# A change to a kernel

A Trainium2 kernel in Tile. Each change is traced through the code before it is run; then its result is given, and at the end why.

## The inputs

From the reference program:

~~~python
D_MODEL = 2048
BATCH = 1
SEQ = 512
DEPTH = 2
DEC_BATCH = 1
DEC_SEQ = 64
PAST_LEN = 128
CHUNK = 64
N_MIXERS = 2
N_A_LAYERS = (DEPTH + 1) // 2
N_B_LAYERS = DEPTH // 2
EPS = 1e-6
NEG_INF = -1e30
A_HEADS = 16
A_HEAD_DIM = D_MODEL // A_HEADS
A_WIDTH = A_HEADS * A_HEAD_DIM
A_LEFT_CHUNKS = 8
A_WINDOW = A_LEFT_CHUNKS * CHUNK
A_BAND = A_WINDOW + CHUNK
REL_CLIP = 128
A_SCALE = A_HEAD_DIM ** -0.5
B_HEADS = 16
B_NOPE = 128
B_ROPE = 64
B_V = 128
B_QK = B_NOPE + B_ROPE
B_Q_RANK = D_MODEL // 4
B_KV_RANK = 512
B_WIDTH = B_HEADS * B_V
B_IN = B_Q_RANK + B_KV_RANK + B_ROPE + B_WIDTH
B_SCALE = B_QK ** -0.5
ROPE_THETA = 10000.0
Q_BLOCK = 128
kernel_name = 'hybrid_chunkband_mla_streaming_step'
_drawn_inputs = setup_inputs
def setup_inputs(seed: int = 0) -> dict:
    key = jax.random.key(seed)
    ks = jax.random.split(key, 26)
    f32 = jnp.float32
    def nrm(k, shape, scale):
        return jax.random.normal(k, shape, f32) * scale
    def gain(k, shape):
        return 1.0 + 0.01 * jax.random.normal(k, shape, f32)
    a_cache = min(A_WINDOW, PAST_LEN)
    na, nb = N_A_LAYERS, N_B_LAYERS
    return {
        'x_prompt': nrm(ks[0], (BATCH, SEQ, D_MODEL), 1.0),
        'x_sample': nrm(ks[1], (DEC_BATCH, DEC_SEQ, D_MODEL), 1.0),
        'cache_a_k': nrm(ks[2], (na, DEC_BATCH, a_cache, A_HEADS, A_HEAD_DIM), 1.0),
        'cache_a_v': nrm(ks[3], (na, DEC_BATCH, a_cache, A_HEADS, A_HEAD_DIM), 1.0),
        'cache_b_ckv': nrm(ks[4], (nb, DEC_BATCH, PAST_LEN, B_KV_RANK), 1.0),
        'cache_b_krope': nrm(ks[5], (nb, DEC_BATCH, PAST_LEN, B_ROPE), 1.0),
        'a_ln': gain(ks[6], (na, D_MODEL)),
        'w_a_in': nrm(ks[7], (na, D_MODEL, 4 * A_WIDTH), D_MODEL ** -0.5),
        'a_q_norm': gain(ks[8], (na, A_HEAD_DIM)),
        'a_k_norm': gain(ks[9], (na, A_HEAD_DIM)),
        'a_rel_bias': nrm(ks[10], (na, A_HEADS, 2 * REL_CLIP + 1), 0.2),
        'w_a_out': nrm(ks[11], (na, A_WIDTH, D_MODEL), A_WIDTH ** -0.5),
        'b_ln': gain(ks[12], (nb, D_MODEL)),
        'w_b_in': nrm(ks[13], (nb, D_MODEL, B_IN), D_MODEL ** -0.5),
        'b_q_a_norm': gain(ks[14], (nb, B_Q_RANK)),
        'w_b_uq': nrm(ks[15], (nb, B_Q_RANK, B_HEADS * B_QK), B_Q_RANK ** -0.5),
        'b_kv_a_norm': gain(ks[16], (nb, B_KV_RANK)),
        'w_b_uk': nrm(ks[17], (nb, B_KV_RANK, B_HEADS * B_NOPE), B_KV_RANK ** -0.5),
        'w_b_uv': nrm(ks[18], (nb, B_KV_RANK, B_HEADS * B_V), B_KV_RANK ** -0.5),
        'b_q_nope_norm': gain(ks[19], (nb, B_NOPE)),
        'b_k_nope_norm': gain(ks[20], (nb, B_NOPE)),
        'b_q_rope_norm': gain(ks[21], (nb, B_ROPE)),
        'b_k_rope_norm': gain(ks[22], (nb, B_ROPE)),
        'w_b_out': nrm(ks[23], (nb, B_WIDTH, D_MODEL), B_WIDTH ** -0.5),
    }
def setup_inputs(seed=0):
    import zlib
    import numpy as np
    out = dict(_drawn_inputs(seed))
    spreads = {}
    factors = {'a_ln': 5.536,
     'a_q_norm': 8.0,
     'a_k_norm': 5.043,
     'a_rel_bias': 4.244,
     'b_ln': 5.72,
     'b_q_a_norm': 8.0,
     'b_kv_a_norm': 5.603,
     'b_q_nope_norm': 8.0,
     'b_k_nope_norm': 8.0,
     'b_q_rope_norm': 8.0,
     'b_k_rope_norm': 6.953,
     'cache_a_k': 8.0,
     'cache_a_v': 8.0}
    for name, (base, spread) in spreads.items():
        noise = np.random.default_rng([zlib.crc32(name.encode()), seed]).standard_normal(out[name].shape)
        drawn = base * np.exp(spread * noise) if base else spread * noise
        out[name] = __import__('jax').numpy.asarray(drawn.astype(out[name].dtype))
    for name, factor in factors.items():
        out[name] = (out[name] * factor).astype(out[name].dtype)
    return out
~~~

## The kernel

This version passes the check below. Parts that the changes do not touch are left out, as marked.

~~~python
import numpy as np
import concourse.bass as bass
import concourse.tile as tile
from concourse import mybir
F32 = mybir.dt.float32
F32R = mybir.dt.float32r
AF = mybir.ActivationFunctionType
ALU = mybir.AluOpType
P = 128
D = 2048
KT = 16
NS = 64
NP = 512
N = NS + NP
NC = 128
NK = NC + N
PK = NC + NS
H = 16
EPS = 1e-6
BIG = 1e30
HUGE = 3e38
A_SCALE = 128 ** -0.5
B_SCALE = 192 ** -0.5
WH = 512
G_LNA, G_LNB, G_CQ, G_CKV, G_AQ, G_AK, G_QN, G_KN, G_QR, G_KR = 0, 16, 32, 36, 40, 41, 42, 43, 44, 45
N_G = 46
class Order:
    def __init__(self, slots):
        self.now = 0.0
        self.free = {t: [0.0] * n for t, n in slots.items()}
        self.streams = []
        self.count = 0
    def spawn(self, rank, gen):
        self.streams.append([rank, self.count, gen, 0.0])
        self.count += 1
        self.streams.sort(key=lambda s: s[:2])
    def ready_at(self, w):
        if w is None:
            return 0.0
        if isinstance(w, str):
            return min(self.free[w])
        if callable(w):
            return 0.0 if w() else None
        return w
# ... lines 45 to 57 left out
    def take(self, tag):
        f = self.free[tag]
        f[f.index(min(f))] = float("inf")
    def give(self, tag, after):
        f = self.free[tag]
        f[f.index(float("inf"))] = self.now + after
class Weights:
    def __init__(self, load, parts, ahead):
        self.load, self.parts, self.ahead = load, list(parts), ahead
        self.next, self.got = 0, []
    def prefetch(self, n):
        while len(self.got) < n and self.next < len(self.parts):
            self.got.append(self.load(*self.parts[self.next]))
            self.next += 1
    def get(self, ahead=None):
        self.prefetch((self.ahead if ahead is None else ahead) + 1)
        return self.got.pop(0)
def build(tc, xT, wa_in, wa_out, wb_in, wuq, wuk, wuqr, wuv, wb_out, kcT, vc, ckvcT, krcT, gains, rtab,
          ident, cosT, sinT, yT, kT, vT, ckvT, krT):
    nc = tc.nc
    nc.scalar.preload_act_table_set("natural_log_exp_and_others")
    with tc.manual_schedule(engines={mybir.EngineType.PE}):
        encoder(tc, xT, wa_in, wa_out, wb_in, wuq, wuk, wuqr, wuv, wb_out, kcT, vc, ckvcT, krcT, gains, rtab,
                ident, cosT, sinT, yT, kT, vT, ckvT, krT)
def encoder(tc, xT, wa_in, wa_out, wb_in, wuq, wuk, wuqr, wuv, wb_out, kcT, vc, ckvcT, krcT, gains, rtab,
            ident, cosT, sinT, yT, kT, vT, ckvT, krT):
    nc = tc.nc
    ACT = nc.scalar
    V = nc.vector
    od_ = Order({"mm": 2, "st": 1, "x": 2})
    def pool(name, bufs=1, side="left", space=None):
        kw = dict(name=name, bufs=bufs)
        if space is None:
            kw["side"] = side
            kw["reuse_waits"] = "tile"
        else:
            kw["space"] = space
        g = tc.tile_pool(**kw)
        return g, g.__enter__()
    def close(g):
        g.__exit__(None, None, None)
    g_d, dram = pool("dram", space=bass.MemoryType.DRAM)
    g_p, psum = pool("psum", space=bass.MemoryType.PSUM)
    g_c, cp = pool("const")
    g_w, wp = pool("weights")
    x1d = dram.tile([D, N], F32, name="x1d")
    od = dram.tile([D, N], F32, name="od")
    qrd = dram.tile([D, N], F32, name="qrd")
    qd = dram.tile([D, N], F32, name="qd")
    def ps_of(tag, name):
        od_.take(tag)
        if tag == "x":
            return psum.tile([P, 512], F32, tag="x", bufs=2, name=name)
        return psum.tile([P, 2, 512], F32, tag=tag, bufs=2 if tag == "mm" else 1, name=name)
    def two(ap):
        return ap.rearrange("p (c n) -> p c n", c=2)
    def matmul(out, lhs, rhs, start, stop, **kw):
        n = rhs.shape[-1]
        if rhs.dtype == F32R:
            od_.now += (n / 2.4 + 3) / 1e3 if n >= 256 else 0.213
        else:
            od_.now += 4 * (n / 2.4 + 2) / 1e3
        nc.tensor.matmul(out, lhs, rhs, start=start, stop=stop, **kw)
    def transpose(out, in_):
        od_.now += 0.109 * in_.shape[-1] / P
        nc.tensor.transpose(out=out, in_=in_, identity=idt)
    idt = cp.tile([P, P], F32, name="idt")
    gn = cp.tile([P, N_G], F32, name="gn")
    nc.gpsimd.dma_start(gn, gains)
    nc.gpsimd.dma_start(idt, ident)
    ones = cp.tile([P, P], F32R, name="ones")
    V.memset(ones.bitcast(F32), 1.0)
    blk = cp.tile([P, P], F32R, name="blk")
    V.memset(blk.bitcast(F32), 0.0)
    V.memset(blk[0:64, 0:64].bitcast(F32), 1.0)
    V.memset(blk[64:128, 64:128].bitcast(F32), 1.0)
    gs = cp.tile([P, 8], F32, name="gs")
    epst = cp.tile([P, 1], F32, name="epst")
    V.memset(epst, EPS)
    onet = cp.tile([P, 1], F32, name="onet")
    V.memset(onet, 1.0)
    def gain(col, to, factor):
        V.tensor_scalar_mul(gs[:, to:to + 1], gn[:, col:col + 1], factor)
        return gs[:, to:to + 1]
    gaq = gain(G_AQ, 0, A_SCALE / 256)
    gak = gain(G_AK, 1, -1.0 / 256)
    gqn = gain(G_QN, 2, B_SCALE / 256)
    gkn = gain(G_KN, 3, -1.0 / 256)
    gqr = gain(G_QR, 4, B_SCALE / 128)
    gkr = gain(G_KR, 5, -1.0 / 128)
    gkva = cp.tile([P, 4], F32, name="gkva")
    V.tensor_scalar_mul(gkva, gn[:, G_CKV:G_CKV + 4], -1.0 / 1024)
    gcq = cp.tile([P, 4], F32, name="gcq")
    V.tensor_scalar_mul(gcq, gn[:, G_CQ:G_CQ + 4], -1.0 / 1024)
    def split(src, hi, lo):
        ACT.copy(hi, src)
        V.tensor_tensor(out=lo, in0=src, in1=hi.bitcast(F32), op=ALU.subtract)
    def split_g(src, col, hi, lo):
        ACT.activation(hi, src, AF.Identity, scale=col)
        V.scalar_tensor_tensor(out=lo, in0=src, scalar=col, in1=hi.bitcast(F32),
                               op0=ALU.mult, op1=ALU.subtract)
    def wload(src, name):
        raw = wp.tile([P, WH], F32, tag="wraw", bufs=WRAW, name=name + "r")
        hi = wp.tile([P, WH], F32R, tag="whi", bufs=WHL, name=name + "h")
        lo = wp.tile([P, WH], F32R, tag="wlo", bufs=WHL, name=name + "l")
        nc.sync.dma_start(raw if len(src.shape) == 2 else raw.rearrange("p (w n) -> p w n", w=src.shape[1]), src)
        split(raw, hi, lo)
        return hi, lo
    def parts_of(w2d, tiles, name, n=4):
        for m in tiles:
            for part in range(n):
                yield w2d[m * P:(m + 1) * P, part * WH:(part + 1) * WH], f"{name}{m}_{part}"
    def mm3(out, lhs, rhs, first, last):
        for j, (a, b) in enumerate(((0, 0), (0, 1), (1, 0))):
            for c in range(len(out)):
                matmul(out[c], lhs[a], rhs[c][b], start=first and j == 0, stop=last and j == 2)
    def proj(ps, ws, xs, width, nkt=KT):
        hh = width // 2
        for kt in range(nkt):
            if kt % 4 == 0:
                hi, lo = ws.get()
            s = slice(kt % 4 * P, kt % 4 * P + P)
            mm3([ps[:, c, :hh] for c in range(2)], (hi[:, s], lo[:, s]),
                [[x[:, c * hh:(c + 1) * hh] for x in xs[kt]] for c in range(2)], kt == 0, kt == nkt - 1)
            yield None
    def two_first(parts):
        parts = list(parts)
        return [parts[j // 2 + j % 2 * 4] for j in range(8)] + parts[8:]
    def both(pss, name, ws, xs, before):
        for m in range(2):
            yield "mm"
            pss.append(ps_of("mm", f"{name}{m}"))
        gens = [proj(ps, ws, xs, N) for ps in pss]
        for kt in range(KT):
            yield from before(kt)
            for g in gens[:1] if kt >= KT - 2 else gens:
                next(g)
                yield None
        yield from gens[1]
    def beside(gen, other, n):
        for j, w in enumerate(gen):
            yield w
            if j % n == 0:
                next(other, None)
    def block_operands(o, o2, pool, name):
        L, R = slice(0, 288), slice(288, 576)
        X = {1: [], 2: [], 3: [], 4: [], 5: [], 6: [], 7: []}
        for j in range(8):
            X[1].append([x[:, L] for x in o2[j]])
            X[2].append([x[:, L] for x in o2[j + 8]])
            X[3].append([x[:, R] for x in o2[j + 8]])
        def put(p, j, src):
            if p == 4:
                hi, lo = [x[:, R] for x in o2[j]]
            else:
                hi = pool.tile([P, 288], F32R, tag="T", bufs=48, name=f"{name}T{p}h{j}")
                lo = pool.tile([P, 288], F32R, tag="T", bufs=48, name=f"{name}T{p}l{j}")
            split(src, hi, lo)
            X[p].append((hi, lo))
        def less(out, a, b):
            V.tensor_tensor(out=out, in0=a, in1=b, op=ALU.subtract)
        def neither(out, a, b):
            V.scalar_tensor_tensor(out=out, in0=a, scalar=-1.0, in1=b, op0=ALU.mult, op1=ALU.subtract)
        def form():
            for j in range(8):
                a, b = o(j)
                less(a[:, L], a[:, L], a[:, R])
                put(5, j, a[:, L])
                less(a[:, R], b[:, R], a[:, R])
                put(7, j, a[:, R])
                neither(b[:, R], b[:, R], a[:, L])
                put(6, j, b[:, R])
                neither(b[:, L], b[:, L], b[:, R])
                late.append(b[:, L])
                yield None
        def last():
            for j in range(8):
                put(4, j, late[j])
        late = []
        return X, form(), last
    SEQ = 5, 1, 2, 6, 4, 7, 3
    def block_weights(w2d, pairs, raw_tile, sum_tile, name):
        def loads():
            for m1, m2 in pairs:
                S = {}
                def block(i, k, c):
                    m, part = (m1, m2)[i - 1], 2 * k - 2 + c
                    return w2d[m * P:(m + 1) * P, part * WH:(part + 1) * WH]
                def add(t, src):
                    nc.gpsimd.dma_start(t, src, accum_op=ALU.add)
                for p in SEQ:
                    for c in range(2):
                        n_ = f"{name}{m1}p{p}{c}"
                        if p == 5:
                            t = S[c] = sum_tile(n_)
                        elif p in (6, 3):
                            t = S[c]
                        else:
                            t = raw_tile(n_)
                        if p in (1, 7):
                            nc.sync.dma_start(t, block(1, 1, c))
                        elif p == 2:
                            nc.sync.dma_start(t, block(1, 2, c))
                        elif p == 4:
                            nc.sync.dma_start(t, block(2, 2, c))
                        elif p == 5:
                            nc.sync.dma_start(t, block(2, 1, c))
                        if p == 5:
                            add(t, block(2, 2, c))
                        elif p == 6:
                            add(t, block(1, 1, c))
                        elif p == 3:
                            add(t, block(1, 2, c))
                        elif p == 7:
                            add(t, block(2, 1, c))
                        yield t, n_
        raws = Ahead(loads(), LOADS)
        for _ in range(14 * len(pairs)):
            src, n_ = raws.get()
            hi = wp.tile([P, WH], F32R, tag="whi", bufs=WHL, name=n_ + "h")
            lo = wp.tile([P, WH], F32R, tag="wlo", bufs=WHL, name=n_ + "l")
            split(src, hi, lo)
            yield hi, lo
    class Ahead:
        def __init__(self, gen, n):
            self.gen, self.n, self.got = gen, n, []
        def fill(self, n):
            while len(self.got) < n:
                x = next(self.gen, None)
                if x is None:
                    break
                self.got.append(x)
        def get(self):
            self.fill(self.n + 1)
            return self.got.pop(0)
    def block_pairs(w2d, X, pairs, raw_tile, sum_tile, residual, out_tile, done, name):
        L, R = slice(0, 288), slice(288, 576)
        ws = Ahead(block_weights(w2d, pairs, raw_tile, sum_tile, name), WHL - 2)
        for m1, m2 in pairs:
            n_ = f"{name}{m1}"
            x1, x2 = residual(m1), residual(m2)
            y1, y2 = out_tile(m1), out_tile(m2)
            for p in SEQ:
                if p == 1:
                    yield "mm"
                    a = ps_of("mm", n_ + "a")[:, 0, :288]
                elif p in (5, 2, 4):
                    yield "x"
                    b = ps_of("x", f"{n_}p{p}")[:, :288]
                if p == 5:
                    c5 = b
                ps = a if p in (1, 6, 7) else c5 if p in (5, 3) else b
                for c in range(2):
                    hi, lo = ws.get()
                    for j in range(4):
                        s = slice(j * P, (j + 1) * P)
                        xh, xl = X[p][4 * c + j]
                        ends = c == 1 and j == 3
                        begins = p not in (6, 7, 3) and c == 0 and j == 0
                        matmul(ps, hi[:, s], xh, begins, False, skip_group_check=True)
                        matmul(ps, hi[:, s], xl, False, False, skip_group_check=True)
                        matmul(ps, lo[:, s], xh, False, ends, skip_group_check=True)
                        yield None
                with tc.high_priority():
                    if p == 7:
                        V.tensor_tensor(out=two(y2), in0=two(y2), in1=ps[:, None, :].to_broadcast((P, 2, 288)),
                                        op=ALU.subtract)
                    else:
                        y, h_, add, op = {5: (y2, R, x2, ALU.subtract), 1: (y1, L, x1, ALU.add),
                                          2: (y1, L, y1, ALU.add), 6: (y1, R, x1, ALU.add),
                                          4: (y2, L, x2, ALU.subtract), 3: (y1, R, y1, ALU.add)}[p]
                        V.tensor_tensor(out=y[:, h_], in0=add[:, h_], in1=ps, op=op)
                if p == 7:
                    od_.give("mm", L_M)
                elif p in (2, 4, 3):
                    od_.give("x", L_M)
            done(m1, y1)
            done(m2, y2)
    def square_sum(acc, src, tp, w, first, name):
        if first:
            ACT.activation(acc, src, AF.Square)
            return
        sq = tp("s1", F32, name + "sq")[:, :w]
        ACT.activation(sq, src, AF.Square)
        V.tensor_tensor(out=acc, in0=acc, in1=sq, op=ALU.add)
    def col_sums(sq, tp, w, ones_ap, name, wait=2.0):
        s2 = tp("s2", F32R, name + "s2")[:, :w]
        s3 = tp("s3", F32R, name + "s3")[:, :w]
        split(sq, s2, s3)
        h = w // 2
        yield od_.now + wait
        yield "st"
        st = ps_of("st", name + "st")
        for j, s in enumerate((s2, s3)):
            for c in range(2):
                matmul(st[:, c, :h], ones_ap, s[:, c * h:(c + 1) * h], start=j == 0, stop=j == 1)
        return st, sq, s2
    def halves(src, tp, w, name):
        a = tp("s1", F32, name + "sq")[:, :w]
        b = tp("s3", F32, name + "s3")[:, :w]
        s = tp("s2", F32R, name + "s2")[:, :w]
        ACT.activation(a[:64, :], src[:64, :], AF.Square)
        ACT.activation(b[:64, :], src[64:, :], AF.Square)
        V.tensor_tensor(out=a[:64, :], in0=a[:64, :], in1=b[:64, :], op=ALU.add)
        ACT.copy(s[:64, :], a[:64, :])
        V.tensor_tensor(out=s[64:, :], in0=a[:64, :], in1=s[:64, :].bitcast(F32), op=ALU.subtract)
        h = w // 2
        yield od_.now + L_HA
        yield "st"
        st = ps_of("st", name + "st")
        for c in range(2):
            matmul(st[:, c, :h], ones, s[:, c * h:(c + 1) * h], start=True, stop=True)
        return st, a, s
    def squares(src, tp, w, ones_ap, name):
        sq = tp("s1", F32, name + "sq")[:, :w]
        ACT.activation(sq, src, AF.Square)
        return (yield from col_sums(sq, tp, w, ones_ap, name, L_SQ))
# ... lines 375 to 396 left out
    def scaled(raw, col, z):
        V.scalar_tensor_tensor(out=raw, in0=raw, scalar=col, in1=z, op0=ALU.mult, op1=ALU.mult)
    def raw_of(ps, tp, w, name):
        raw = tp("raw", F32, name)[:, :w]
        ACT.copy(two(raw), ps[:, :, :w // 2])
        od_.give("mm", L_M)
        return raw
    def gate(ps, rs, dst, tp, name):
        V.tensor_tensor(out=two(dst), in0=ps, in1=two(rs), op=ALU.mult)
        u = tp("s1", F32, name + "u")[:, :N]
        ACT.activation(u, dst, AF.Abs)
        ACT.activation(u, u, AF.Exp, scale=-1.0)
        ACT.activation(u, u, AF.Ln, bias=onet[:, 0:1])
        V.scalar_tensor_tensor(out=u, in0=dst, scalar=0.0, in1=u, op0=ALU.min, op1=ALU.subtract)
        ACT.activation(u, u, AF.Exp)
        V.tensor_tensor(out=dst, in0=dst, in1=u, op=ALU.mult)
    def softmax(s_ps, w, nb, pp, name):
        pr = pp.tile([P, 512], F32, tag="P", bufs=2, name=name + "P")[:, :w]
        sm = pp.tile([P, 4], F32, tag="sm", bufs=4, name=name + "sm")
        V.tensor_tensor_reduce(out=pr, in0=s_ps, in1=nb, op0=ALU.add, op1=ALU.min, scale=1.0,
                               scalar=HUGE, accum_out=sm[:, 0:1])
        od_.give("x", L_X)
        ACT.activation(pr, pr, AF.Exp, bias=sm[:, 0:1], scale=-1.0, accum_out=sm[:, 1:2])
        V.reciprocal(sm[:, 2:3], sm[:, 1:2])
        V.tensor_scalar_mul(pr, pr, sm[:, 2:3])
        return pr
    def attention(score, scored, tailing, nb, nbs, pt, late, pp, name):
# ... lines 424 to 437 left out
        def t_tile(i):
# ... lines 439 to 441 left out
            if i < 0:
                transpose(tps[:, :P], pr[i][:, :P])
                transpose(tps[:NS, P:2 * P], pr[i][:, P:PK])
                pts = pp.tile([P, 2 * NS], F32, tag="pts", bufs=1, name=name + "pts")
# ... lines 446 to 489 left out
    def make_pt(pp):
        pt = []
        for x in "hl":
            t = pp.tile([P, 13, P], F32R, name="pt" + x)
            V.memset(t[:, 11, :].bitcast(F32), 0.0)
            pt.append(t)
        return pt
    g_t1, t1 = pool("t1")
    g_o, op_ = pool("oa")
    g_at, ap_ = pool("atta", side="right")
    def tpa(tag, dt, name):
        return ap_.tile([P, N], dt, tag=tag, bufs={"acc": 1, "s1": S1A, "s2": S2A, "s3": S3A, "raw": 3}.get(tag, 2), name=name)
# ... lines 502 to 506 left out
    def load_x(kt):
        x = op_.tile([P, N], F32, tag="o", bufs=16, name=f"x{kt}")
        xs.append(x)
        nc.sync.dma_start(x, xT[kt * P:(kt + 1) * P, :])
        hi = t1.tile([P, N], F32R, tag="hl", bufs=32, name=f"hh{kt}")
        lo = t1.tile([P, N], F32R, tag="hl", bufs=32, name=f"hl{kt}")
        split_g(x, gn[:, G_LNA + kt:G_LNA + kt + 1], hi, lo)
        h.append((hi, lo))
# ... lines 515 to 517 left out
    EX = ap_.tile([P, N], F32, name="EX")
    rs = ap_.tile([P, N], F32, name="rs")
    ptA = make_pt(ap_)
    nbA = []
    for i in range(2):
        t = ap_.tile([P, 512], F32, name=f"nbA{i}")
# ... lines 524 to 527 left out
    def stats_a(acc):
        st = yield from col_sums(acc, tpa, N, ones, "lna", L_LN)
        z = rnorm(st, D, N, keep=EX)
        V.tensor_scalar_mul(rs, z, -0.5 / D)
        state["ln"] = od_.now + L_RS
    def head_a(hd):
        n_ = f"a{hd}"
        got = {}
        def qk_chain(which, ps):
            col = gak if which else gaq
            raw = raw_of(ps, tpa, N, f"{n_}raw{which}")
            if which:
                kc = ap_.tile([P, NC], F32, tag="kc", bufs=2, name=n_ + "kc")
                nc.sync.dma_start(kc, kcT[hd * P:(hd + 1) * P, :])
            yield lambda: state["ln"]
            st = yield from halves(raw, tpa, N, f"{n_}{which}")
# ... lines 544 to 547 left out
            if which == 0:
                hi = ap_.tile([P, N], F32R, tag="qh", bufs=1, name=n_ + "qh")
                lo = ap_.tile([P, N], F32R, tag="ql", bufs=1, name=n_ + "ql")
                split(raw, hi, lo)
            else:
                nc.gpsimd.dma_start(kT[hd * P:(hd + 1) * P, :], raw)
                hi = ap_.tile([P, NK], F32R, tag="kh", bufs=1, name=n_ + "kh")
                lo = ap_.tile([P, NK], F32R, tag="kl", bufs=1, name=n_ + "kl")
# ... lines 556 to 559 left out
        def v_chain(pss, tag):
            yield lambda: state["ln"]
            vt = tpa("raw", F32, n_ + "vt")
            for j, ps in enumerate(pss):
# ... lines 564 to 566 left out
                od_.give(tag, L_M)
            nc.gpsimd.dma_start(vT[hd * P:(hd + 1) * P, :], vt)
            vs = ap_.tile([P, 2, P], F32, tag="vs", bufs=2, name=n_ + "vs")
            nc.sync.dma_start(vs[:, 0, :], vc[hd * P:(hd + 1) * P, :])
            yield max(od_.now, state["ln"]) + 2.0
            yield "x"
            tps = ps_of("x", n_ + "vts")
            transpose(tps[:NS, :P], vt[:, :NS])
            V.tensor_copy(vs[:NS, 1, :], tps[:NS, :P])
            od_.give("x", L_X)
            yield "x"
            tps = ps_of("x", n_ + "vtp")
            for i in range(4):
                transpose(tps[:, i * P:(i + 1) * P], vt[:, NS + i * P:NS + (i + 1) * P])
            vh = ap_.tile([P, 512], F32R, tag="vh", bufs=1, name=n_ + "vh")
            vl = ap_.tile([P, 512], F32R, tag="vl", bufs=1, name=n_ + "vl")
            split(tps, vh, vl)
            od_.give("x", L_T)
            got["v"] = vh, vl, vs
        def g_chain(ps):
            sg = op_.tile([P, N], F32, tag="o", bufs=16, name=n_ + "sg")
            if hd == 0:
                ACT.copy(two(sg), ps)
                od_.give("st", L_M)
                ps = two(sg)
            yield lambda: state["ln"]
            gate(ps, rs, sg, tpa, n_)
            if hd > 0:
                od_.give("mm", L_M)
            got["g"] = sg, max(od_.now, state["ln"]) + L_G
        def bias():
            T = ap_.tile([P, 256], F32, tag="T", bufs=2, name=n_ + "T")
            nc.sync.dma_start(T, rtab[hd * P:(hd + 1) * P, :])
            nb = nbA[hd % 2]
            nbs = ap_.tile([P, PK], F32, tag="nbs", bufs=1, name=n_ + "nbs")
            V.tensor_scalar(out=nb[:, 256:], in0=T, scalar1=T[:, 0:1], scalar2=-1.0,
                            op0=ALU.subtract, op1=ALU.mult)
            V.tensor_copy(nbs, nb[:, 256:256 + PK])
            V.memset(nb[0:64, 448:], BIG)
            return nb, nbs
        def attend():
            yield lambda: 0 in got and 1 in got
            (qh, ql), (kh, kl) = got[0], got[1]
            nb, nbs = bias()
            def score(out, q0, k0, n):
                mm3([out], (qh[:, q0:q0 + P], ql[:, q0:q0 + P]), [(kh[:, k0:k0 + n], kl[:, k0:k0 + n])],
                    True, True)
            def scored():
                state["scored"] = hd
            def late():
                if "v" not in got or "g" not in got:
                    return None
                vh, vl, vs = got["v"]
                return ([lambda kt, t=t: t[:, kt * P:(kt + 1) * P] for t in (vh, vl)],
                        vs[:, 0, :], vs[:NS, 1, :], got["g"])
            yield from attention(score, scored, lambda: None, nb, nbs, ptA, late, ap_, n_)
            oA[hd] = got["g"][0]
        od_.spawn(0, attend())
        if hd == 0:
            pq, pk, pg = (ps_of(tag, f"{n_}p{x}") for tag, x in (("mm", "q"), ("mm", "k"), ("st", "g")))
            pv = [ps_of("x", f"{n_}pv{c}") for c in range(2)]
            outs = [[p[:, c, :288] for c in range(2)] for p in (pq, pk)] + [[p[:, :288] for p in pv]]
            outs.append([pg[:, c, :288] for c in range(2)])
            acc = tpa("acc", F32, "lna_acc")
            for kt in range(KT):
                hi, lo = ws.get(3)
                for w in range(4):
                    s = slice(w * P, (w + 1) * P)
                    mm3(outs[w], (hi[:, s], lo[:, s]), [[x[:, c * 288:(c + 1) * 288] for x in h[kt]] for c in range(2)],
                        kt == 0, kt == KT - 1)
                yield None
                if kt + 4 < KT:
                    load_x(kt + 4)
                square_sum(acc, xs[kt], tpa, N, kt == 0, f"lna{kt}")
            od_.spawn(1, qk_chain(0, pq))
            od_.spawn(1, qk_chain(1, pk))
            od_.spawn(1, v_chain([p[:, None, :288] for p in pv], "x"))
            od_.spawn(1, g_chain(pg[:, :, :288]))
            od_.spawn(1, stats_a(acc))
            return
        for which in range(4):
            yield "mm"
            ps = ps_of("mm", f"{n_}p{which}")
            yield from proj(ps, ws, h, N)
            if which < 2:
                od_.spawn(1, qk_chain(which, ps))
            elif which == 2:
                od_.spawn(1, v_chain([ps[:, :, :288]], "mm"))
            else:
                od_.spawn(1, g_chain(ps[:, :, :288]))
    oA = [None] * H
    def layer_a():
        for hd in range(H):
            yield from head_a(hd)
        state["in"] = True
    def heads_a(kt):
        for j in range(kt, min(kt + 3, H)):
            if o2[j] is None:
                if j > kt and oA[j] is None:
                    break
                yield lambda: oA[j] is not None
                hi = t1.tile([P, N], F32R, tag="hl", bufs=32, name=f"oh{j}")
                lo = t1.tile([P, N], F32R, tag="hl", bufs=32, name=f"ol{j}")
                split(oA[j], hi, lo)
                o2[j] = hi, lo
    wo = Weights(wload, two_first(parts_of(wa_out, range(4), "wao")), 3)
    first = []
    def out_first_a():
        yield lambda: state["in"]
        yield from both(first, "ao", wo, o2, heads_a)
    od_.spawn(5, layer_a())
    od_.spawn(6, out_first_a())
    od_.run()
    close(g_at)
    g_T, Tp = pool("blocksa", side="right")
    X, form_a, last_a = block_operands(lambda j: (oA[j], oA[j + 8]), o2, Tp, "ao")
    g_ao, aop = pool("aout", side="right")
    def tpo(tag, dt, name):
        return aop.tile([P, N], dt, tag=tag, bufs=1 if tag in ("s1", "acc") else 2, name=name)
    acc = tpo("acc", F32, "lnb_acc")
    def raw_a(name):
        return op_.tile([P, WH], F32, tag="o", bufs=16, name=name)
    def residual_a(m):
        xr = tpo("xr", F32, f"xr{m}")
        nc.sync.dma_start(xr, xT[m * P:(m + 1) * P, :])
        return xr
    def done_a(m, x1):
        nc.gpsimd.dma_start(x1d[m * P:(m + 1) * P, :], x1)
        square_sum(acc, x1, tpo, N, m == 0, f"lnb{m}")
    def out_a():
        for m in range(4):
            xr = residual_a(m)
            if m < 2:
                ps = first[m]
            else:
                yield "mm"
                ps = ps_of("mm", f"ao{m}")
                yield from beside(proj(ps, wo, o2, N), form_a, 4)
            x1 = tpo("x1", F32, f"x1_{m}")
            V.tensor_tensor(out=two(x1), in0=ps[:, :, :288], in1=two(xr), op=ALU.add)
            od_.give("mm", L_M)
            done_a(m, x1)
        last_a()
        yield from block_pairs(wa_out, X, [(m, m + 1) for m in range(4, KT, 2)], raw_a, raw_a, residual_a,
                               lambda m: tpo("x1", F32, f"x1_{m}"), done_a, "ao")
    od_.spawn(5, out_a())
    od_.run()
    close(g_o)
    close(g_t1)
    g_b, bp = pool("keepb")
    rs = bp.tile([P, N], F32, name="rsb")
    ckv = [(bp.tile([P, NK], F32R, name=f"ckvh{m}"), bp.tile([P, NK], F32R, name=f"ckvl{m}")) for m in range(4)]
    KR = (bp.tile([P, NK], F32R, name="KRh"), bp.tile([P, NK], F32R, name="KRl"))
    sh_b, sl_b = (bp.tile([P, N], F32R, tag="sg", bufs=SGB, name=f"lnb_s{j}") for j in range(2))
    split(acc, sh_b, sl_b)
    close(g_ao)
    close(g_T)
    g_x1, x1p = pool("x1", side="right")
    g_l, lp = pool("lat")
    g_r, lrp = pool("latraw")
    def tpl(tag, dt, name):
        if tag == "raw":
            return lrp.tile([P, N], dt, tag=tag, bufs=RAWB, name=name)
        bufs = {"s1": SB, "s2": SB, "s3": S3}.get(tag, 1)
        return lp.tile([P, N], dt, tag=tag, bufs=bufs, name=name)
    h = []
    for m in range(KT):
        x1 = tpl("raw", F32, f"bx{m}")
        nc.sync.dma_start(x1, x1d[m * P:(m + 1) * P, :])
        hi = x1p.tile([P, N], F32R, tag="x1", bufs=32, name=f"bh{m}")
        lo = x1p.tile([P, N], F32R, tag="x1", bufs=32, name=f"bl{m}")
        split_g(x1, gn[:, G_LNB + m:G_LNB + m + 1], hi, lo)
        h.append((hi, lo))
    cq = [(lp.tile([P, N], F32R, name=f"cqh{m}"), lp.tile([P, N], F32R, name=f"cql{m}")) for m in range(4)]
    EX = lp.tile([P, N], F32, name="EXb")
    cos = lp.tile([P, N], F32, name="cos")
    sin = lp.tile([P, N], F32, name="sin")
    nc.gpsimd.dma_start(cos, cosT)
    nc.gpsimd.dma_start(sin, sinT)
    flag = {"ln": False, "cq": False, "ckv": 0, "scored": -1, "gates": 0, "heads": 0, "rot": 0, "prepared": 0, "tail": -1}
    gates, heads, vals = {}, {}, {}
    raws = []
    def stats_b():
        yield od_.now + L_LB
        yield "st"
        st = ps_of("st", "lnb_st")
        for j, s in enumerate((sh_b, sl_b)):
            for c in range(2):
                matmul(st[:, c, :288], ones, s[:, c * 288:(c + 1) * 288], start=j == 0, stop=j == 1)
        z = rnorm((st, lp.tile([P, N], F32, tag="s1", bufs=SB, name="lnb_t"), sl_b), D, N, keep=EX)
        V.tensor_scalar_mul(rs, z, -0.5 / D)
        flag["ln"] = True
    def rope(x, name):
        sw = tpl("sw", F32, name + "sw")
        for j in range(4):
            i = j ^ 1
            nc.sync.dma_start(sw[j * 32:(j + 1) * 32, :], x[i * 32:(i + 1) * 32, :])
        V.tensor_tensor(out=x, in0=x, in1=cos, op=ALU.mult)
        V.tensor_tensor(out=sw, in0=sw, in1=sin, op=ALU.mult)
        V.tensor_tensor(out=x, in0=x, in1=sw, op=ALU.add)
    cq_acc = lp.tile([P, N], F32, name="cq_acc")
    ckv_acc = lp.tile([P, N], F32, name="ckv_acc")
    def q_latent(m, ps):
        raw = raw_of(ps, tpl, N, f"cqraw{m}")
        raws.append(raw)
        square_sum(cq_acc, raw, tpl, N, m == 0, f"cq{m}")
        if m < 3:
            return
        mine = raws[:]
        raws.clear()
        yield lambda: flag["ln"]
        st = yield from col_sums(cq_acc, tpl, N, ones, "cq", 6.0)
        z = rnorm(st, 512, N, base=EX, coef=512 * EPS / D)
        for j in range(4):
            scaled(mine[j], gcq[:, j:j + 1], z)
            split(mine[j], *cq[j])
        yield od_.now + L_CQ
        flag["cq"] = True
    def kv_latent(m, ps):
        raw = raw_of(ps, tpl, N, f"ckvraw{m}")
        raws.append(raw)
        square_sum(ckv_acc, raw, tpl, N, m == 0, f"ckv{m}")
        cc = lp.tile([P, NC], F32, tag="cc", bufs=1, name=f"cc{m}")
        nc.sync.dma_start(cc, ckvcT[m * P:(m + 1) * P, :])
        split(cc, ckv[m][0][:, :NC], ckv[m][1][:, :NC])
        if m < 3:
            return
        st = yield from col_sums(ckv_acc, tpl, N, ones, "ckv", 6.0)
        z = rnorm(st, 512, N, base=EX, coef=512 * EPS / D)
        for j in range(4):
            scaled(raws[j], gkva[:, j:j + 1], z)
            nc.gpsimd.dma_start(ckvT[j * P:(j + 1) * P, :], raws[j])
            split(raws[j], ckv[j][0][:, NC:], ckv[j][1][:, NC:])
    def rotary_key(ps):
        raw = raw_of(ps, tpl, N, "krraw")
        st = yield from squares(raw, tpl, N, blk, "kr")
        scaled(raw, gkr, rnorm(st, 64, N, base=EX, coef=64 * EPS / D))
        rope(raw, "kr")
        nc.gpsimd.dma_start(krT, raw[:64, :])
        split(raw, KR[0][:, NC:], KR[1][:, NC:])
        cc = lp.tile([P, NC], F32, tag="cc", bufs=1, name="krc")
        nc.sync.dma_start(cc, krcT)
        split(cc, KR[0][:, :NC], KR[1][:, :NC])
    def gate_of(hd, ps, tp):
        yield lambda: flag["ln"]
        sg = bp.tile([P, N], F32, tag="sg", bufs=SGB, name=f"g{hd}sg")
        gate(ps[:, :, :288], rs, sg, tp, f"g{hd}")
        od_.give("mm", L_M)
        gates[hd] = sg, od_.now + L_G
    def latents():
        ws = Weights(wload, parts_of(wb_in, LAT, "wb"), LAHEAD)
        for m in LAT:
            yield "mm"
            ps = ps_of("mm", f"lat{m}")
            yield from proj(ps, ws, h, N)
            od_.spawn(1, q_latent(m, ps) if m < 4 else kv_latent(m - 4, ps) if m < 8 else rotary_key(ps)
                      if m == 8 else gate_of(m - 9, ps, tpl))
    def queries():
        order = []
        for pr in range(8):
            order += parts_of(wuqr, [pr], "wr", 1)
            order += parts_of(wuq, [2 * pr, 2 * pr + 1], "wq", 1)
        wr = Weights(wload, order, 1)
        wr.prefetch(1)
        yield lambda: flag["cq"]
        for n in range(24):
            pr, j = n // 3, n % 3
            yield lambda: flag["rot"] >= n - DEEP
            yield "mm"
            ps = ps_of("mm", f"u{n}")
            yield from proj(ps, wr, cq, N, 4)
            od_.spawn(1, query_chain(2 * pr + j - 1, ps) if j else rotary_chain(pr, ps))
    def query_chain(hd, ps):
        n_ = f"q{hd}"
        raw = raw_of(ps, tpl, N, n_ + "raw")
        st = yield from squares(raw, tpl, N, ones, n_)
        scaled(raw, gqn, rnorm(st, P, N))
        nc.gpsimd.dma_start(qd[hd * P:(hd + 1) * P, :], raw)
        yield od_.now + L_CH
        flag["rot"] += 1
    def rotary_chain(pr, ps):
        n_ = f"r{pr}"
        raw = raw_of(ps, tpl, N, n_ + "raw")
        st = yield from squares(raw, tpl, N, blk, n_)
        scaled(raw, gqr, rnorm(st, 64, N))
        rope(raw, n_)
        hi = tpl("qrh", F32R, n_ + "hi")
        lo = tpl("qrl", F32R, n_ + "lo")
        split(raw, hi, lo)
        for j in range(2):
            a = slice(j * 64, j * 64 + 64)
            r0 = (2 * pr + j) * P
            nc.sync.dma_start(qrd[r0:r0 + 64, :], hi[a, :].bitcast(F32))
            nc.sync.dma_start(qrd[r0 + 64:r0 + 128, :], lo[a, :].bitcast(F32))
        yield od_.now + L_CH
        flag["rot"] += 1
    od_.spawn(0, stats_b())
    od_.spawn(5, latents())
    od_.spawn(3, queries())
    od_.run()
    close(g_r)
    close(g_l)
    g_h, hp = pool("headsb")
    def tph(tag, dt, name):
        return hp.tile([P, NK], dt, tag=tag, bufs={"s1": S1H, "s2": S2H, "s3": 1}.get(tag, 2), name=name)
    mask = hp.tile([P, 512], F32, name="mask")
    V.memset(mask, 0.0)
    V.memset(mask[0:64, 448:], BIG)
    ptB = make_pt(hp)
    o2, since = [None] * H, [0.0] * H
    def gates_b():
        ws = Weights(wload, parts_of(wb_in, range(11, 25), "wb"), 1)
        for hd in range(2, H):
            yield lambda: flag["heads"] >= hd - GA
            yield "mm"
            ps = ps_of("mm", f"g{hd}")
            for _ in proj(ps, ws, h, N):
                flag["gates"] += hd == H - 1
                yield None
            yield lambda: flag["heads"] >= hd - SGB + 1
            od_.spawn(2, gate_of(hd, ps, tph))
    def prepare():
        order = []
        for hd in range(H):
# ... lines 891 to 903 left out
    def values_of(pr, w):
        n_ = f"v{pr}"
        VH = hp.tile([P, 4, 256], F32R, tag="VH", bufs=2, name=n_ + "VH")
        VL = hp.tile([P, 4, 256], F32R, tag="VL", bufs=2, name=n_ + "VL")
        VS = hp.tile([P, 2, 256], F32, tag="VS", bufs=2, name=n_ + "VS")
# ... lines 909 to 926 left out
    def key_chain(hd, ps):
        n_ = f"b{hd}k"
        raw = raw_of(ps, tph, NK, n_ + "raw")
        st = yield from halves(raw, tph, NK, n_)
        t0 = od_.now
        scaled(raw, gkn, rnorm(st, P, NK))
        yield lambda: flag["scored"] >= hd - 1
        hi = hp.tile([P, NK], F32R, tag="kh", bufs=1, name=n_ + "h")
        lo = hp.tile([P, NK], F32R, tag="kl", bufs=1, name=n_ + "l")
        split(raw, hi, lo)
        yield max(t0 + L_RN, od_.now + L_SP)
        got[hd, 1] = hi, lo
    def fetch():
        for hd in range(H):
            n_ = f"b{hd}q"
            raw = hp.tile([P, N], F32, tag="qf", bufs=1, name=n_ + "f")
            nc.gpsimd.dma_start(raw, qd[hd * P:(hd + 1) * P, :])
            yield lambda: flag["scored"] >= hd - 1
            qr = hp.tile([P, N], F32R, tag="QR", bufs=1, name=n_ + "QR")
            nc.gpsimd.dma_start(qr, qrd[hd * P:(hd + 1) * P, :])
            hi = hp.tile([P, N], F32R, tag="qh", bufs=1, name=n_ + "h")
            lo = hp.tile([P, N], F32R, tag="ql", bufs=1, name=n_ + "l")
# ... lines 949 to 951 left out
    def attend_one(hd):
        yield lambda: (hd, 0) in got and (hd, 1) in got and flag["tail"] >= hd - 1
        yield from attend(hd)
    def attend(hd):
        n_ = f"b{hd}"
        (qh, ql, qr), (kh, kl) = got[hd, 0], got[hd, 1]
        def score(out, q0, k0, n):
            mm3([out], (qh[:, q0:q0 + P], ql[:, q0:q0 + P]), [(kh[:, k0:k0 + n], kl[:, k0:k0 + n])], True, False)
            matmul(out, qr[:, q0:q0 + P], KR[0][:, k0:k0 + n], start=False, stop=False)
            matmul(out, qr[:, q0:q0 + P], KR[1][:, k0:k0 + n], start=False, stop=True)
        def scored():
            flag["scored"] = hd
        def tailing():
            flag["tail"] = hd
        def late():
            if hd // 2 not in vals or hd not in gates:
                return None
            VH, VL, VS = vals[hd // 2]
            c0 = (hd % 2) * P
            return ([lambda kt, t=t: t[:, kt, c0:c0 + P] for t in (VH, VL)], VS[:, 0, c0:c0 + P],
                    VS[:NS, 1, c0:c0 + P], gates[hd])
        yield from attention(score, scored, tailing, mask, mask[:, :PK], ptB, late, hp, n_)
        flag["heads"] = hd + 1
        sg = gates[hd][0]
        nc.gpsimd.dma_start(od[hd * P:(hd + 1) * P, :], sg)
        if hd >= H - DIRECT:
            yield lambda: flag["gates"] == KT and o2[hd - 1] is not None
            out_split(hd, sg)
    def out_split(kt, o):
        hi = x1p.tile([P, N], F32R, tag="x1", bufs=32, name=f"boh{kt}")
        lo = x1p.tile([P, N], F32R, tag="x1", bufs=32, name=f"bol{kt}")
        split(o, hi, lo)
        o2[kt] = hi, lo
        since[kt] = od_.now
    def reload(kt):
        o = tph("s1", F32, f"bo{kt}")[:, :N]
        nc.sync.dma_start(o, od[kt * P:(kt + 1) * P, :])
        out_split(kt, o)
    def reloads():
        for j in range(H - DIRECT):
            yield lambda: flag["gates"] > j and flag["heads"] > j
            reload(j)
            yield od_.now + L_RE
    def heads_in(kt):
        yield lambda: o2[kt] is not None
        yield since[kt] + 4.0
    wo = Weights(wload, two_first(parts_of(wb_out, range(4), "wbo")), 3)
    first = []
    def out_first():
        yield lambda: flag["gates"] == KT
        yield from both(first, "bo", wo, o2, heads_in)
# ... lines 1003 to 1011 left out
    close(g_b)
    g_bo, bo = pool("bout")
    def raw_b(name):
        return bo.tile([P, WH], F32, tag="o", bufs=16, name=name)
    def residual_b(m):
        xr = bo.tile([P, N], F32, tag="xr", bufs=2, name=f"bxr{m}")
        nc.sync.dma_start(xr, x1d[m * P:(m + 1) * P, :])
        return xr
    def out_tile_b(m):
        return bo.tile([P, N], F32, tag="y", bufs=2, name=f"by{m}")
    def done_b(m, y):
        nc.gpsimd.dma_start(yT[m * P:(m + 1) * P, :], y)
    def pair_b(j):
        t = []
        for kt in (j, j + 8):
            t.append(bo.tile([P, N], F32, tag="o", bufs=16, name=f"bf{kt}"))
            nc.gpsimd.dma_start(t[-1], od[kt * P:(kt + 1) * P, :])
        return t
    oB = Ahead((pair_b(j) for j in range(8)), 5)
# ... lines 1031 to 1053 left out
L_G, L_CQ, L_M, L_V, L_LN, L_HA, L_LB = 5.8, 10.0, 1.5, 5.0, 5.0, 8.0, 4.0
ATT = "t0 s2 t1 s3 o-1 t2 t3"
DIRECT, GA, WRAW, WHL, SGB, DEEP, VA, LOADS = 2, 2, 3, 5, 2, 2, 2, 3
LAT = (0, 1, 2, 3, 8, 4, 5, 6, 7, 9, 10)
LAHEAD = 1
RAWB, SB, S1H, S2H, S3 = 7, 4, 3, 1, 1
S1A, S2A, S3A, L_RS = 3, 2, 1, 5.0
L_SQ, L_RN, L_SP, L_X, L_SM, L_T, L_RE, L_CH, L_ST = 7.0, 11.5, 4.6, 2.3, 3.5, 2.9, 1.2, 4.0, 4.0
_OUTS = [("yT", (D, N)), ("kT", (D, N)), ("vT", (D, N)), ("ckvT", (512, N)), ("krT", (64, N))]
def lay_out(x_prompt, x_sample, cache_a_k, cache_a_v, cache_b_ckv, cache_b_krope, a_ln, w_a_in, a_q_norm, a_k_norm,
# ... lines 1064 to 1066 left out
    def tiles(w, width=P):
        k, m = w.shape
        return c(np.asarray(w).reshape(k // P, P, m // width, width).transpose(2, 1, 0, 3).reshape(
            m // width * P, k // P * width))
# ... lines 1071 to 1085 left out
    f["krcT"] = c(np.tile(np.asarray(cache_b_krope)[0, 0].T, (2, 1)))
    def cols(v):
        return np.asarray(v)[0].reshape(-1, P).T
    def twice(v):
        return np.tile(np.asarray(v)[0], 2)[:, None]
# ... lines 1091 to 1104 left out
def kernel(**inputs):
# ... lines 1106 to 1109 left out
    args = {k: nc.dram_tensor(k, a.shape, F32, kind="ExternalInput").ap() for k, a in arrays.items()}
    for k, s in _OUTS:
        args[k] = nc.dram_tensor(k, s, F32, kind="ExternalOutput").ap()
# ... lines 1113 to 1115 left out
    def tok(a):
        return np.ascontiguousarray(a[:, :NS].T)[None], np.ascontiguousarray(a[:, NS:].T)[None]
# ... lines 1118 to 1122 left out
    def heads(a):
        return a.reshape(1, 1, a.shape[1], H, P)
    return yp, ys, heads(kp), heads(vp), cp[None], rp[None], heads(ks), heads(vs), cs[None], rs[None]
~~~

## The check

Each version is built for the chip and then run in the instruction-level simulator with its race detector on. The run must end, and the outputs must be finite and agree with the reference within bounds. A version can fail by a data race, a semaphore race, a deadlock, NaN or inf, wrong values, a read of memory that it has not written, or a refusal by the build. The simulator fills memory that was never written with NaN and refuses most reads of bytes that still belong to an earlier tile. Tile gives a tile its slot at its first write; tiles of one tag take their slots in the order in which the code first writes them, while other ready work may be reordered; a deadlock over slots is found when the kernel is built. The race detector takes semaphore waits and drains, with what follows from them, as order. Queue order serves between TensorE's matmuls and transposes, except in the row-tile case below; on another engine it does not order a compute instruction's write after an earlier compute instruction's read, whatever the distance. It also counts as data races, when nothing orders them, two engines on one PSUM bank and 32-partition quadrant, reads included; two matmuls from different row tiles of one tiling mode into one bank and quadrant; and two Pool instructions in which different Q7 cores both read or both write the same 16 partitions, the cores being counted from each operand's start partition. A wait on an engine's compute instruction covers its earlier compute instructions. Most reads of SBUF or PSUM bytes last written under another tensor's name are refused, padding included.

## Change 1, to the kernel above

~~~diff
--- before.py
+++ after.py
@@ -210,8 +210,8 @@
             if p == 4:
                 hi, lo = [x[:, R] for x in o2[j]]
             else:
-                hi = pool.tile([P, 288], F32R, tag="T", bufs=48, name=f"{name}T{p}h{j}")
-                lo = pool.tile([P, 288], F32R, tag="T", bufs=48, name=f"{name}T{p}l{j}")
+                hi = pool.tile([P, 288], F32R, tag=f"T{p}", bufs=16, name=f"{name}T{p}h{j}")
+                lo = pool.tile([P, 288], F32R, tag=f"T{p}", bufs=16, name=f"{name}T{p}l{j}")
             split(src, hi, lo)
             X[p].append((hi, lo))
         def less(out, a, b):
@@ -726,13 +726,13 @@
     g_r, lrp = pool("latraw")
     def tpl(tag, dt, name):
         if tag == "raw":
-            return lrp.tile([P, N], dt, tag=tag, bufs=RAWB, name=name)
+            return lrp.tile([P, N], dt, tag="raw", bufs=RAWB, name=name)
         bufs = {"s1": SB, "s2": SB, "s3": S3}.get(tag, 1)
         return lp.tile([P, N], dt, tag=tag, bufs=bufs, name=name)
     h = []
     for m in range(KT):
         x1 = tpl("raw", F32, f"bx{m}")
-        nc.sync.dma_start(x1, x1d[m * P:(m + 1) * P, :])
+        nc.gpsimd.dma_start(x1, x1d[m * P:(m + 1) * P, :])
         hi = x1p.tile([P, N], F32R, tag="x1", bufs=32, name=f"bh{m}")
         lo = x1p.tile([P, N], F32R, tag="x1", bufs=32, name=f"bl{m}")
         split_g(x1, gn[:, G_LNB + m:G_LNB + m + 1], hi, lo)
~~~

### Trace

1. The diff by hunk.
 - Hunk 1, `put` in `block_operands`: tag `"T"` with `bufs=48` becomes `f"T{p}"` with `bufs=16`. Shape [128, 288] F32R and names are unchanged. SBUF only.
 - Hunk 2a, `tpl`: `tag=tag` becomes `tag="raw"` inside `if tag == "raw"`.
 - Hunk 2b, layer B load loop: the DMA from `x1d` into `bx{m}` moves from `nc.sync` to `nc.gpsimd`. It touches DRAM tile `x1d`, the `raw` slots (RAWB = 7) and the Pool DMA queue.

2. How many tiles does each new tag receive? The tile calls sit in the `else` of `if p == 4`. `form()` calls `put(5, ...)`, `put(7, ...)` and `put(6, ...)` once per `j`, and `last()` calls only `put(4, ...)`, which takes `o2[j]` halves. For j = 0, T5 gets slots 0 and 1, as do T7 and T6. For j = 4 each tag fills slots 8 and 9. For j = 7 each fills 14 and 15. That is 16 tiles per tag, so no slot is claimed twice and no tile waits for a release.

3. Does `form_a` run exactly eight trips? `beside(proj(ps, wo, o2, N), form_a, 4)` steps it at proj yields 0, 4, 8 and 12. Two projections (m = 2, 3) give eight steps, each ending at the `yield None` after one `j`. `last_a()` then finds eight entries in `late`. A ninth step would meet the default of `next(other, None)`. The count agrees with 16 slots per tag.

4. Space: 288 × 4 = 1152 bytes per partition per tile. Before, 48 × 1152 = 55296. After, 3 × 16 × 1152 = 55296. The footprint does not grow, and the tile shape is identical under all three tags.

5. Can a new tag name collide with another tag in the same pool? In layer A, `Tp` is used only by `block_operands`. `bias` uses tag "T" in `ap_`, another pool that is closed beforehand. The printed `bo` tags are "o", "xr" and "y". The layer B call of `block_operands` is left out, but it runs the same `form` and needs the same 16 per tag for one call. Matmul operands come through `X[p]`, holding tile references rather than tags, so readers `X[5]`, `X[6]` and `X[7]` still see the tiles that `split` wrote.

6. Hunk 2a: under its condition `tag` equals "raw", so the literal is the same value. Nothing follows from it.

7. Is the moved DMA legal? Source and destination are F32, [128, 576], without transpose, cast or accumulate. The destination is SBUF. The Trainium skill's DMA page ties only the plain DMA transpose to SP/ACT; plain copies may come from GpSimd. One row is 2304 contiguous bytes, so the transfer has few runs, like the `x1d` stores already issued there.

8. Is the read of `x1d` ordered behind its write? `done_a` issues `nc.gpsimd.dma_start(x1d[m * P:(m + 1) * P, :], x1)` on the same queue. The skill's DMA page warns that the same queue or engine does not order a read after an earlier DMA's write; only the full completion semaphore does. Queue order therefore cannot close this. `x1d` is a Tile DRAM tile, so the read of rows m·128 to m·128+127 is a tracked read-after-write, and the DMA producer has its own tracked processor, separate from Pool's instruction stream. A semaphore wait is generated. The same dependence, gpsimd store then gpsimd load, occurs with `od` in `done`-side stores and `pair_b`. Every row is written: out_a stores m = 0..3, and `block_pairs` calls `done(m1, y1)` and `done(m2, y2)` for 4..15.

9. Does slot reuse stay ordered? Loads m = 0..6 take seven raw slots; m = 7 waits for `split_g` of bx0, on ScalarE and VectorE; m = 15 waits for bx8. Those reads are tracked, as are the older owners of the region under `reuse_waits`. The later `cqraw` tiles come after all sixteen in tag order, as before.

10. Can the Pool queue now block in a circle? Load 7 needs split 0, which needs load 0 and two of 32 `x1` slots, none of which recycles during the loop. Loads 0 to 6 need `x1d` stores, all earlier in program order and independent of layer B. `cos` and `sin` loads may stand behind them, but no `split_g` reads `cos` or `sin`. The `x1d` stores need layer A's VectorE sums, not these loads. PE order, set by `Order`, has no changed estimates. No cycle closes.

11. Could SWDGE's ring writes meet VectorE's use of the shared port? The skill describes that as blocking for the length of an instruction, hence delay, not altered data.

12. Forecast: no fault was found. The riskiest new access is the gpsimd read of `x1d` right behind gpsimd stores; the tracked dependence on the `x1d` DRAM tile closes it with a completion wait. The tag split holds exactly 16 tiles each in unchanged space. The version is expected to pass.

Verdict before the run: it passes the check (chance of passing: 95 in 100).

### Result

The version passed the check. It also gave the right result on a Trainium2 chip.

## Why change 1 passed

A near version deadlocked:

~~~text
DeadlockException: Deadlock detected!
Tile q6raw_14987 (needed by I-14988, InstTensorCopy from kernel.py::401) is waiting for a slot of tag 'raw1' of pool 'latraw' (bufs=1); all of that tag's slots are held by ckvraw0_14486.
Tile wq9_0h_15184 (needed by I-15187, InstTensorCopy from kernel.py::153) is waiting for a slot of tag 'whi' of pool 'weights' (bufs=5); all of that tag's slots are held by wb6_0h_14870, wb6_1h_15078, wb6_2h_15159, wq8_0h_15115, wr4_0h_15012.
Tile wq10_0r_15336 (needed by I-15339, InstDMACopy from kernel.py::163) is waiting for a slot of tag 'wraw' of pool 'weights' (bufs=3); all of that tag's slots are held by wb6_3r_15305, wq9_0r_15183, wr5_0r_15267.
[cut]
~~~

From that version to this one:

~~~diff
--- before.py
+++ after.py
@@ -725,11 +725,7 @@
     g_l, lp = pool("lat")
     g_r, lrp = pool("latraw")
-    turn = [3]
-    for j in range(RAWB):
-        lrp.tile([P, 1], F32, tag=f"raw{j}", bufs=1, name=f"raw{j}")
     def tpl(tag, dt, name):
         if tag == "raw":
-            turn[0] += 1
-            return lrp.tile([P, N], dt, tag=f"raw{turn[0] % RAWB}", bufs=1, name=name)
+            return lrp.tile([P, N], dt, tag="raw", bufs=RAWB, name=name)
         bufs = {"s1": SB, "s2": SB, "s3": S3}.get(tag, 1)
         return lp.tile([P, N], dt, tag=tag, bufs=bufs, name=name)
~~~

The easiest place to break is the slot choice for the layer B `raw` tiles. The passing line is `return lrp.tile([P, N], dt, tag="raw", bufs=RAWB, name=name)`: one tag with RAWB = 7 slots, so a new tile may take any free one. Change 1 writes a literal there that equals `tag` under its `if`.

`kv_latent` appends each raw and keeps it until m = 3, so at most four of the seven slots are held for the ckv statistics. Three remain for `query_chain`, `rotary_chain` and `rotary_key`, which release theirs by themselves.

The near version used `tag=f"raw{turn[0] % RAWB}", bufs=1`, which ties each tile to one fixed slot by counting. Its message says that `q6raw` waits for `raw1`, "all of that tag's slots are held by ckvraw0". `ckvraw0` is freed only after the m = 3 projection. The message still shows `wb6` weights in `whi`, so that projection lies ahead. Likely the PE order and the weight slots close the cycle: `q6raw` must be copied out before its "mm" slot is freed. The rule is from the message: a tile waits for a slot of its own tag.

The `T{p}` split is safe by count: eight `put` calls with two tiles each fill 16 slots. The moved load reads `x1d`, a tracked Tile tensor.

The trace in hindsight. The pass was reached for sound reasons. Steps 2 and 3 decided the tag split (16 tiles against 16 slots, eight steps of `form_a`), step 6 the literal, and step 8 the moved load.

Step 8 is false in one detail: the `od` stores are called "`done`-side stores", but they stand in `attend`, as `nc.gpsimd.dma_start(od[hd * P:(hd + 1) * P, :], sg)`; `done_b` stores to `yT`.

Step 10 rests partly on the left-out `run` for the PE order. The second `block_operands` call in step 5 is left out too. The clean build settles both doubts about slots, and the detector's run settles the order of the `x1d` load in the simulator; the chip run gave the right result as well.

To carry over. When a tag with several slots is split into tags, count the tiles each new tag receives and check whether a long-held tile can own the only slot that a later tile may take.
